# A change to a kernel

A Trainium2 kernel in raw Bass. Each change is traced through the code before it is run; then its result is given, and at the end why.

## The inputs

From the reference program:

~~~python
D_MODEL = 1024
BATCH = 1
SEQ = 1024
DEPTH = 1
DEC_BATCH = 8
DEC_SEQ = 8
PAST_LEN = 1024
PAGE_SIZE = 128
HEAD_DIM = 64
SSD_HEADS = 8
SSD_GROUPS = 2
SSD_STATE = 128
SSD_CONV = 4
SSD_CHUNK = 128
NSA_HEADS = 8
NSA_KV_HEADS = 2
CMP_BLOCK = 32
CMP_STRIDE = 16
CMP_HIDDEN = 256
SLC_BLOCK = 64
SLC_TOPN = 16
WINDOW = 512
REL_BUCKETS = 32
REL_MAX_DIST = 128
MEM_TOKENS = 256
MEM_HEADS = 4
D_FF = 2816
Q_BLOCK = 128
EPS = 1e-6
NEG = -1e30
SSD_INNER = SSD_HEADS * HEAD_DIM
NSA_INNER = NSA_HEADS * HEAD_DIM
MIX_WIDTH = SSD_INNER + NSA_INNER
SSD_CONV_DIM = SSD_INNER + 2 * SSD_GROUPS * SSD_STATE
KV_WIDTH = NSA_KV_HEADS * HEAD_DIM
NSA_GROUP = NSA_HEADS // NSA_KV_HEADS
MEM_INNER = MEM_HEADS * HEAD_DIM
IN_SPLITS = (SSD_INNER, SSD_CONV_DIM, SSD_HEADS, NSA_INNER, KV_WIDTH, KV_WIDTH, KV_WIDTH, KV_WIDTH, KV_WIDTH, KV_WIDTH, 3 * NSA_HEADS)
IN_COLS = sum(IN_SPLITS)
kernel_name = 'hymba_ssd_nsa_macaron_decode_step'
~~~

The reference program's inputs, by name, type and shape:

~~~text
x_prompt: float32 [1, 1024, 1024]
x_sample: float32 [8, 8, 1024]
cache_kv_cmp: float32 [1, 80, 128, 2, 2, 64]
cache_kv_slc: float32 [1, 80, 128, 2, 2, 64]
state_win_kv: float32 [1, 8, 512, 2, 2, 64]
state_ssd: float32 [1, 8, 8, 64, 128]
state_conv: float32 [1, 8, 3, 1024]
cache_mem_kv: float32 [1, 8, 256, 2, 4, 64]
page_table: int32 [8, 8]
mem_prompt: float32 [1, 256, 1024]
norm_ffn1: float32 [1, 1024]
w_ffn1_in: float32 [1, 1024, 5632]
w_ffn1_out: float32 [1, 2816, 1024]
norm_mix: float32 [1, 1024]
w_in: float32 [1, 1024, 2848]
conv_w: float32 [1, 4, 1024]
conv_b: float32 [1, 1024]
dt_bias: float32 [1, 8]
a_log: float32 [1, 8]
d_skip: float32 [1, 8]
norm_ssd_out: float32 [1, 512]
cmp_pos_k: float32 [1, 32, 64]
cmp_w1_k: float32 [1, 2048, 256]
cmp_w2_k: float32 [1, 256, 64]
cmp_pos_v: float32 [1, 32, 64]
cmp_w1_v: float32 [1, 2048, 256]
cmp_w2_v: float32 [1, 256, 64]
norm_nsa_out: float32 [1, 512]
w_out: float32 [1, 1024, 1024]
norm_mem_q: float32 [1, 1024]
norm_mem_kv: float32 [1, 1024]
w_mem_q: float32 [1, 1024, 256]
w_mem_kv: float32 [1, 1024, 512]
w_mem_out: float32 [1, 256, 1024]
norm_ffn2: float32 [1, 1024]
w_ffn2_in: float32 [1, 1024, 5632]
w_ffn2_out: float32 [1, 2816, 1024]
rel_bias: float32 [32, 8]
norm_final: float32 [1024]
~~~

## The kernel

This version passes the check below. Parts that the changes do not touch are left out, as marked.

~~~python
from contextlib import ExitStack
import numpy as np
import concourse.bass as bass
from concourse import mybir
F32 = mybir.dt.float32
BF16 = mybir.dt.bfloat16
F32R = mybir.dt.float32r
I32 = mybir.dt.int32
ALU = mybir.AluOpType
ACT = mybir.ActivationFunctionType
AX_X = mybir.AxisListType.X
P = 128
D_MODEL = 1024
SEQ = 1024
DEC_BATCH = 8
DEC_SEQ = 8
SAMPLE = DEC_BATCH * DEC_SEQ
KT = D_MODEL // P
GROUPS = 3
# ... lines 20 to 39 left out
class FusedNorm:
    def __init__(self, core, ctx, xT, gain, sets, h_hi, h_lo, tag, bank, pairs=None, arrivals=None,
                 gain_landed=None, summed_before=False):
        self.arrivals, self.gain_landed, self.summed_before = arrivals, gain_landed, summed_before
        self.core, self.xT, self.gain, self.h_hi, self.h_lo, self.bank = core, xT, gain, h_hi, h_lo, bank
        self.units = [(g, s) for g in range(GROUPS) for s in sets]
        self.per_group = sum(s[1] for s in sets)
        sb = lambda name, n: ctx.enter_context(core.nc.sbuf_tensor(f"{tag}_{name}", [P, n, TG], F32))
        self.sq, self.h = pairs or (sb("squares", 2), sb("normed", 2))
        self.rms, self.inv = sb("rms", 1), sb("inv_rms", 1)
        self.sq_ready, self.summed, self.rms_ready, self.inv_ready = map(
            core.sem, ("sq_ready", "sq_summed", "rms_ready", "inv_ready"))
# ... lines 52 to 139 left out
        self.core, self.bank, self.ones, self.sq, self.sums = core, bank, ones, squares, sums
# ... lines 141 to 168 left out
class FinalNorm:
    def __init__(self, core, xT, gain, running, rms, inv, store):
        self.core, self.xT, self.gain, self.running, self.store = core, xT, gain, running, store
        self.rms, self.inv = rms, inv
        self.rms_ready, self.inv_ready, self.y_ready, self.stored = map(
            core.sem, ("fin_rms_ready", "fin_inv_ready", "y_ready", "y_stored"))
    def roots(self, act, g):
# ... lines 176 to 178 left out
        act.activation(self.rms, self.running.bank(g)[:, :TG], ACT.Sqrt, bias=self.core.eps[:, 0:1]
                       ).then_inc(self.rms_ready, 1)
    def invert(self, dve, g):
        dve.wait_ge(self.rms_ready, g + 1)
        if g:
            dve.wait_ge(self.y_ready, g * KT)
        dve.reciprocal(self.inv, self.rms).then_inc(self.inv_ready, 1)
        dve.wait_ge(self.inv_ready, g + 1)
    def scale(self, dve, g, k):
        dve.scalar_tensor_tensor(self.xT[:, k, groups(g)], self.xT[:, k, groups(g)], self.gain[:, k:k + 1],
                                 self.inv, ALU.mult, ALU.mult).then_inc(self.y_ready, 1)
    def stores(self, sp):
        half = KT // 2
        for g in range(GROUPS):
            for part in range(2):
                sp.wait_ge(self.y_ready, g * KT + (part + 1) * half)
                sp.dma_start(self.store[:, part * half:(part + 1) * half, groups(g)],
                             self.xT[:, part * half:(part + 1) * half, groups(g)]).then_inc(self.stored, 16)
        sp.wait_ge(self.stored, 16 * 2 * GROUPS)
# ... lines 198 to 201 left out
HALVES, PARTS_OF_HALF, COLS = 2, 2, 272
HALF = PARTS_OF_HALF * COLS
K_PAIRS = KT // 2
# ... lines 205 to 212 left out
A11, A12, S1, S3, S2, S4, A22 = range(7)
# ... lines 214 to 217 left out
AS_WEIGHTS_COME = ("M1", "M2", "M5", "M7", "M6", "M3", "M4")
AS_BANKS_COME = ("M6", "M7", "M5", "M2", "M4", "M3", "M1")
UPPER_BANKS_FIRST = ("M5", "M6", "M7", "M1", "M2", "M4", "M3")
# ... lines 221 to 223 left out
def in_two_types(nc, stack, name, shape):
    place = (nc.sbuf_base + 63) // 64 * 64
# ... lines 226 to 233 stand in the diff
    acts = nc.dram_tensor(f"scratch_{tag}_act", (FT, P, HALVES * HALF), F32, kind="Internal").ap()
    bank = lambda n: bank_a[:, n, :] if n < 4 else bank_b[:, n - 4, :]
    order = [(u, m) for u in range(2) for m in UPPER_BANKS_FIRST]
    for u in range(2, U):
        late = [(u - 1, "M3"), (u - 1, "M4")] if u > 2 else []
        order += [(u, "M1"), (u, "M2")] + late + [(u, "M6"), (u, "M5"), (u, "M7")]
# ... lines 240 to 247 left out
    with ExitStack() as ctx:
        base = (nc.sbuf_base + 63) // 64 * 64
        place = base
        at = {}
        for name, size in (("h_hi", 2 * N * K_PAIRS * COLS), ("h_lo", 2 * N * K_PAIRS * COLS), ("raw", 2048),
                           ("w", N * 1024), ("sums", 2 * 2 * COLS), ("v", COLS), ("u22", COLS), ("prod", 2 * COLS),
                           ("b12", 2 * COLS), ("inv", 2 * HALF)):
            at[name] = place
            place += 4 * size
        ctx.enter_context(nc.sbuf_tensor(f"{tag}_arena", [P, (place - nc.sbuf_base + 3) // 4], F32))
        def tensor_at(name, shape, offset, dt=F32):
            return nc.alloc_sbuf_tensor_at(f"{tag}_{name}", shape, dt, offset=offset)
        operand = [P, PARTS_OF_HALF, N, K_PAIRS, COLS]
        h_hi, h_lo = (tensor_at(name, operand, at[name], F32R) for name in ("h_hi", "h_lo"))
        h_raw, squares_at = tensor_at("h_raw", operand, at["h_lo"]), tensor_at("h_squares", operand, at["h_hi"])
        raw = tensor_at("w_raw", [P, 4, K_PAIRS * P], at["raw"])
        w = tensor_at("w", [P, N, 2, K_PAIRS * P], at["w"], F32R)
        w_raw = tensor_at("w_sum", [P, N, 2, K_PAIRS * P], at["w"])
        sums = tensor_at("sums", [P, 2, HALVES, COLS], at["sums"])
        v, u22 = tensor_at("v", [P, COLS], at["v"]), tensor_at("u22", [P, COLS], at["u22"])
        prod = tensor_at("prod", [P, HALVES, COLS], at["prod"])
        b12 = tensor_at("b12", [P, 2, COLS], at["b12"])
        inv = tensor_at("inv", [P, HALVES * HALF], at["inv"])
        sq = squares_at[:, 1, 0:4, K_PAIRS - 1, :]
        def squares_of(j):
            if j == PREPS - 1:
                return [b12[:], sums[:, 1]]
            return [sums[:, 1], by_halves(inv[:])[:, :, 1, :]] if j == PREPS - 2 else [sq[:, 0:2], sq[:, 2:4]]
        def act_slot(g, op):
            hi, lo, fresh = (t[:, g, op].rearrange("p k c -> p (k c)") for t in (h_hi, h_lo, h_raw))
# ... lines 278 to 304 left out
        run_sq = tensor_at("run_squares", [P, 4, TG], at["h_hi"] + 4 * T1 * K_PAIRS * COLS)
        run_sums = tensor_at("run_sums", [P, 2, TG], at["h_hi"] + 4 * T1 * K_PAIRS * COLS + 4 * 4 * TG)
        fin_rows = tensor_at("fin_rows", [P, 2, TG], fin_at)
        scaled_x, b12_free, turned, sq_ready, sq_summed, rms_ready, inv_ready = map(
            core.sem, ("xg_ready", "b12_taken", "t_steps", "sq_ready", "sq_summed", "rms_ready", "inv_ready"))
# ... lines 310 to 315 stand in the diff
        gate_scaled, gate_done, gate_twice, prod_ready, act_stored = map(
            core.sem, ("gate_scaled", "gate_done", "gate_scaled_twice", "prod_ready", "act_stored"))
# ... lines 318 to 345 left out
        with nc.Block() as block:
            @block.sync
            def _(sp):
                def load_up(f, half):
                    if f and half == 0:
                        sp.wait_ge(w_ready, N * (f - 1) + S3 + 1)
# ... lines 352 to 354 left out
                    sp.dma_start(raw[:, half::2, :], w_in[f].rearrange("p (b c) -> p b c", b=4)[:, half::2, :]
                                 ).then_inc((up_landed, up_rest_landed)[half], 16)
                def load_first():
                    load_up(0, 0)
                    load_up(0, 1)
# ... lines 360 to 365 left out
                def load_down(i):
# ... lines 367 to 369 left out
                    if len(a.shape) == 3:
                        src = src.rearrange("p (s c) -> p s c", s=2)
# ... lines 372 to 379 stand in the diff
                for u in range(2, U - 1):
                    more = u % 2 == 0 and u // 2 + 1 < FT
# ... lines 382 to 424 left out
            def _(act):
                def round_w(f, a):
                    if a in (A11, A12, A22):
                        act.wait_ge(up_landed if a == A11 else up_rest_landed, 16 * (f + 1))
                    else:
                        act.wait_ge(s_made, (N - 2) * f + {S3: 1, S1: 2, S4: 4, S2: 5}[a])
                    if f:
                        act.wait_ge(m_ready, made_at[2 * f - 1, READ_BY[a]])
                    act.activation(w[:, a, 0, :], fresh(a), ACT.Copy).then_inc(w_hi_ready, 1)
                def square(j):
                    act.wait_ge(arrivals[j], 32)
# ... lines 436 to 443 left out
                def scale(j):
                    g, kp = divmod(j, K_PAIRS)
                    if arrivals is not None:
                        act.wait_ge(arrivals[j], 32)
                    act.wait_ge(turned, 4 * max(j - 1, OWN_SCALES))
                    src = x_block(xT, j)
                    by = lambda k: gain[:, k:k + 1]
                    act.activation(b12[:, j % 2, :], src[:, 0, 1, :], ACT.Copy, scale=by(kp))
                    act.activation(h_raw[:, g, B11, kp, :], src[:, 0, 0, :], ACT.Copy, scale=by(kp))
                    act.activation(h_raw[:, g, B21:B22 + 1, kp, :], src[:, 1, :, :], ACT.Copy, scale=by(kp + K_PAIRS)
                                   ).then_inc(scaled_x, 1)
                def round_h(j):
                    g, kp = divmod(j, K_PAIRS)
                    act.wait_ge(turned, 4 * (j + 1))
                    if not summed_before and j == PREPS - 1:
                        act.wait_ge(sq_summed, j - 1)
                    act.activation(h_hi[:, g, :, kp, :], h_raw[:, g, :, kp, :], ACT.Copy).then_inc(h_hi_ready, 1)
                def root(g):
                    act.wait_ge(sq_summed, (g + 1) * K_PAIRS)
                    if g == 0:
                        act.wait_ge(m_ready, N)
                    for h in range(HALVES):
                        act.activation(by_halves(inv[:])[:, h, g, :].rearrange("p (s c) -> p s c", s=2),
                                       bank_a[:, 2 * h:2 * h + 2, COLS:COLS + COLS // 2], ACT.Sqrt,
                                       bias=core.eps[:, 0:1]).then_inc(rms_ready, 1)
# ... lines 469 to 477 left out
                    act.activation(wide(weight_part(i, 0)), wide(weight_part(i, 2)), ACT.Copy).then_inc(k_hi_ready, 1)
                def first_copy(u):
# ... lines 480 to 492 stand in the diff
                    round_h(j)
                    if not summed_before and j >= 2:
                        square(j - 1)
                    if j + OWN_SCALES < PREPS:
                        scale(j + OWN_SCALES)
                    if j == K_PAIRS:
                        first_copy(0)
                        if not summed_before:
# ... lines 501 to 510 left out
                for u in range(2, U):
# ... lines 512 to 516 left out
                    act.activation(gate_view(u)[:, 0, :], p_bank[:, 0:COLS], ACT.Copy).then_inc(m1_copied, 1)
# ... lines 518 to 533 left out
                    act.activation(v[:], p_bank[:, 0:COLS], ACT.Copy).then_inc(v_copied, 1)
                    act.wait_ge(m_ready, made_at[u, "M5"])
                    act.wait_ge(prod_ready, 2 * u if u > 2 else 2)
                    act.activation(u22[:], r_bank[:, 0:COLS], ACT.Copy).then_inc(m5_copied, 1)
# ... lines 538 to 554 left out
            def _(pe):
                def steps(out, u, m, ks, first, last, chained=False):
                    a, b = PRODUCTS[m]
                    g = u % 2
                    for k in ks:
                        hi, lo = (w[:, a, part, k * P:(k + 1) * P] for part in range(2))
# ... lines 561 to 567 left out
                def square_sums(j):
                    kp = j % K_PAIRS
                    for n, of in enumerate(squares_of(j)):
                        pe.wait_ge(sq_ready, 2 * j + n + 1)
                        for b in range(4):
                            h, s = divmod(b, 2)
                            mm = pe.matmul(bank_a[:, b, COLS:COLS + COLS // 2], core.mean_model[:],
                                           of[:, h, s * (COLS // 2):(s + 1) * (COLS // 2)], start=False,
                                           stop=kp == K_PAIRS - 1 and n == 1, skip_group_check=True)
                    mm.then_inc(sq_summed, 1)
# ... lines 578 to 585 stand in the diff
                            square_sums(PREPS - 1)
                        pe.wait_ge(h_ready, u * K_PAIRS + kp + 1)
                        turns = AS_WEIGHTS_COME
                        if u and kp == 0:
                            turns = AS_BANKS_COME
                        elif last:
                            turns = UPPER_BANKS_FIRST
# ... lines 593 to 598 stand in the diff
                                else:
                                    pe.wait_ge(first_steps, added[m])
                                if m == "M2" and not summed_before:
                                    pe.wait_ge(rms_ready, HALVES)
                            if last and m == "M1" and not summed_before:
                                if u:
                                    pe.wait_ge(rms_ready, 2 * HALVES)
                                else:
                                    square_sums(K_PAIRS - 1)
# ... lines 608 to 676 left out
            def _(dve):
                def scale(j):
                    g, kp = divmod(j, K_PAIRS)
                    if arrivals is not None:
                        dve.wait_ge(arrivals[j], 32)
                        if j == 0:
                            dve.wait_ge(gain_landed, 16)
                    src = x_block(xT, j)
                    by = lambda k: gain[:, k:k + 1]
                    dve.tensor_scalar(h_raw[:, g, B11, kp, :], src[:, 0, 0, :], by(kp), None, ALU.mult)
                    dve.tensor_scalar(b12[:, j % 2, :], src[:, 0, 1, :], by(kp), None, ALU.mult)
                    dve.tensor_scalar(h_raw[:, g, B21:B22 + 1, kp, :], src[:, 1, :, :], by(kp + K_PAIRS), None, ALU.mult
                                      ).then_inc(scaled_x, 1)
                def turn(j):
                    g, kp = divmod(j, K_PAIRS)
                    at_ = lambda op: h_raw[:, g, op, kp, :]
                    extra = b12[:, j % 2, :]
                    dve.wait_ge(scaled_x, j + 1)
                    dve.tensor_tensor(at_(T1), extra, at_(B11), ALU.subtract).then_inc(turned, 1)
                    dve.tensor_tensor(at_(T3), at_(B22), extra, ALU.subtract).then_inc(turned, 1)
                    dve.wait_ge(turned, 4 * j + 1)
                    dve.tensor_tensor(at_(T2), at_(B22), at_(T1), ALU.subtract).then_inc(turned, 1)
                    dve.wait_ge(turned, 4 * j + 3)
                    dve.tensor_tensor(at_(T4), at_(B21), at_(T2), ALU.subtract).then_inc(turned, 1)
                def rest_h(j):
                    g, kp = divmod(j, K_PAIRS)
                    dve.wait_ge(h_hi_ready, j + 1)
                    dve.tensor_tensor(h_lo[:, g, :, kp, :], h_raw[:, g, :, kp, :], h_hi[:, g, :, kp, :].bitcast(F32),
                                      ALU.subtract).then_inc(h_ready, 1)
# ... lines 706 to 729 left out
                def first_unit(u, between):
# ... lines 731 to 743 left out
                    if u == 0 and not summed_before:
                        dve.wait_ge(rms_ready, HALVES)
# ... lines 746 to 776 left out
                def invert(g):
                    if summed_before:
                        dve.wait_ge(rms_ready, GROUPS)
                    else:
                        dve.wait_ge(rms_ready, (g + 1) * HALVES)
# ... lines 782 to 784 left out
                def c12(u):
                    dve.wait_ge(m_ready, made_at[u, "M3"])
                    dve.wait_ge(v_copied, u - 1)
                    dve.tensor_tensor(gate_view(u)[:, 1, :], v[:], unit_banks(u)[2][:, 0:COLS], ALU.add
# ... lines 789 to 793 left out
                def split_down(i):
                    dve.wait_ge(k_hi_ready, 2 * i + 2)
                    dve.tensor_tensor(wide(weight_part(i, 1)), wide(weight_part(i, 2)),
# ... lines 797 to 808 stand in the diff
                rest_w(0, S1)
# ... lines 810 to 818 stand in the diff
                    if j + 1 < PREPS:
                        turn(j + 1)
                    rest_h(j)
                    if j == K_PAIRS:
# ... lines 823 to 825 left out
                rest_w(1, A11)
# ... lines 827 to 905 left out
NAT, NAT_PIECE = 288, 144
# ... lines 907 to 910 left out
HEAD_DIM = 64
# ... lines 912 to 934 left out
    sb = lambda name, shape, dt=F32: core.ctx.enter_context(nc.sbuf_tensor(f"const_{name}", shape, dt))
    all_consts = sb("all", [P, CONSTS])
    core.ident, core.tri, core.tri_seq, core.same_seq, core.ones = (
        all_consts[:, i * P:(i + 1) * P] for i in range(5))
    core.seq_mask = all_consts[:, 5 * P:5 * P + DEC_BATCH]
    core.sees_cmp = all_consts[:, CONSTS - 1:]
    core.mean_model, core.mean_inner = sb("mean_model", [P, P]), sb("mean_inner", [P, P])
    core.eps = sb("eps", [P, 1])
    core.all_consts = all_consts
# ... lines 944 to 977 left out
    before = sum(sum(n) for n in UNITS_BEHIND[:c]) + sum(UNITS_BEHIND[c][:place])
# ... lines 979 to 982 left out
def scan_and_compress_stage(core, i, o, nat, dt, dta, xc, y, proj, scratch, kc, vc, n_pool, v_stored):
# ... lines 984 to 987 left out
    with ExitStack() as ctx:
        sb = lambda name, shape, dt=F32: ctx.enter_context(nc.sbuf_tensor(f"ssd_{name}", shape, dt))
        ps = lambda name, n: ctx.enter_context(nc.psum_tensor(f"ssd_{name}_ps", [P, n], F32))
# ... lines 991 to 1017 left out
        half = DEC_BATCH // 2
# ... lines 1019 to 1423 left out
NSA_HEADS, KV_GROUPS, GROUP_HEADS = 8, 2, 4
# ... lines 1425 to 1441 left out
MEM_TOKENS, MEM_HEADS = 256, 4
MT = MEM_TOKENS // P
MI = MEM_HEADS * HEAD_DIM
# ... lines 1445 to 1448 left out
def mix_stage(core, x, gain, sums_in, h_hi, h_lo, i, o, nat, dt, dta, xc, y, rows, store, tail, x_spill, spilled, rows_stored,
# ... lines 1450 to 1459 left out
    with ExitStack() as ctx:
        sb = lambda name, shape, dt=F32: ctx.enter_context(nc.sbuf_tensor(f"mix_{name}", shape, dt))
        raw = sb("w_raw", [P, 2, KT * NAT_PIECE])
# ... lines 1463 to 1469 left out
        ps = ctx.enter_context(nc.psum_tensor("mix_ps", [P, R, 512], F32))
# ... lines 1471 to 1502 left out
        with nc.Block() as block:
# ... lines 1504 to 1563 left out
            def _(pe):
# ... lines 1565 to 1567 left out
                for d, (n, u) in enumerate(order):
# ... lines 1569 to 1586 left out
                    for k in range(KT):
                        hi, lo = weight(w_hi, n, k), weight(w_lo, n, k)
# ... lines 1589 to 1789 left out
def prompt_nsa_stage(core, nat, kc, vc, proj, rows_dram, o_t, spare, spare_r, sample):
# ... lines 1791 to 1796 left out
    NB = 3
    with ExitStack() as ctx:
        sb = lambda name, shape, dt=F32: ctx.enter_context(nc.sbuf_tensor(f"pn_{name}", shape, dt))
        ps = lambda name, n: ctx.enter_context(nc.psum_tensor(f"pn_{name}_ps", [P, n, 512], F32))
# ... lines 1801 to 1810 left out
        prob = sb("prob", [P, NB, 1024])
        neg_max = sb("neg_max", [P, 2, 2])
        sums, rec = sb("sums", [P, NB, 2]), sb("rec", [P, NB, 2])
        half = SLOTS * 4 * P
        own_probt = sb("prob_t", [P, half])
        probt = [a.rearrange("p (n g r t) -> p n g r t", n=SLOTS, g=KV_GROUPS, r=2)
# ... lines 1817 to 1823 left out
        after = half + H * cmp_width
# ... lines 1825 to 1830 left out
        s_ps, t_ps, o_ps = ps("s", 4), ps("t", 2), ps("o", 2)
# ... lines 1832 to 1887 left out
        with nc.Block() as block:
# ... lines 1889 to 1959 left out
            def _(pe):
# ... lines 1961 to 2013 left out
                def turn(u):
                    b, n = units[u][3], len(key_tiles(u))
                    pe.wait_ge(scaled, u + 1)
                    if u:
                        wait_first_copy(pe, u - 1)
                    for m in range(min(n, 4)):
                        mm = pe.transpose(t_ps[:, 0, m * P:(m + 1) * P], prob[:, u % NB, m * P:(m + 1) * P],
                                          core.ident[:])
                    mm.then_inc(t_first, 1)
                    if not has_rest[u]:
                        return
                    if u:
                        pe.wait_ge(pt_act, act_copies[u])
                    for m in range(4, n):
                        mm = pe.transpose(t_ps[:, 1, (m - 4) * P:(m - 3) * P], prob[:, u % NB, m * P:(m + 1) * P],
                                          core.ident[:])
                    if b:
                        mm = pe.transpose(t_ps[:N_CMP, 1, P:2 * P], prob[:, u % NB, 5 * P:5 * P + N_CMP],
                                          core.ident[:])
                    mm.then_inc(t_rest, 1)
# ... lines 2034 to 2156 left out
            def _(dve):
# ... lines 2158 to 2176 left out
                def scale(u):
                    i, g, r, b = units[u]
                    h, w = g * GROUP_HEADS + r, len(key_tiles(u)) * P
                    mine = prob[:, u % NB]
                    dve.wait_ge(p_ready, u + 1)
                    dve.reciprocal(rec[:, u % NB, 0:1 + b], sums[:, u % NB, 0:1 + b]).then_inc(rec_ready, 1)
                    dve.wait_ge(rec_ready, u + 1)
                    m = dve.tensor_scalar(mine[:, 0:w], mine[:, 0:w], rec[:, u % NB, 0:1], gates[:, i, h, 1 + b:2 + b],
                                          ALU.mult, ALU.mult)
                    if b:
                        own = mine[:, 5 * P:5 * P + N_CMP]
                        m = dve.tensor_scalar(own, own, rec[:, u % NB, 1:2], gates[:, i, h, 0:1], ALU.mult, ALU.mult)
                    m.then_inc(scaled, 1)
# ... lines 2190 to 2198 left out
                def rest_table(n):
                    source, hi, lo, _, _ = tables[n]
# ... lines 2201 to 2245 left out
PAGE_SLOTS = 3
class SampleInputs:
    def __init__(self, core, ctx, nat, proj, rows_dram, rules, page_table, gates_dram, slc_pages, win_kv, n_pool):
        self.slc_pages, self.win_kv, self.n_pool = slc_pages, win_kv, n_pool
        self.core, self.nat, self.proj, self.rows_dram = core, nat, proj, rows_dram
        self.rules, self.page_table, self.gates_dram = rules, page_table, gates_dram
        sb = lambda name, shape, dt=F32: ctx.enter_context(core.nc.sbuf_tensor(f"sn_{name}", shape, dt))
# ... lines 2253 to 2264 left out
        self.win_rows = core.nc.alloc_sbuf_tensor_at("sn_win_kv", [P, PAGE_SLOTS, 2, 2 * WINDOW], F32,
                                                     offset=place + PAGE_SLOTS * page_size)
# ... lines 2267 to 2274 left out
    def load_first(self, queue, b2):
        queue.wait_ge(self.table_landed, 16)
        self.load_past(queue, 0, b2, self.pages[:, 0], self.win_rows[:, 0])
    def sigmoid(self, act):
        act.activation(self.gate_nat[:], self.nat[:NEW, TOK_TILES - 1, 264:288], ACT.Sigmoid).then_inc(self.gate_done, 1)
    def load(self, pool):
# ... lines 2281 to 2290 left out
        half = NSA_HEADS * DEC_SEQ
# ... lines 2292 to 2312 left out
def sample_nsa_stage(core, nat, kc, vc, given, slc_pages, win_kv, mixed, inner_gain, first_inv, spare, n_pool, x_back):
# ... lines 2314 to 2316 left out
    with ExitStack() as ctx:
        sb = lambda name, shape, dt=F32: ctx.enter_context(nc.sbuf_tensor(f"sn_{name}", shape, dt))
        ps = lambda name, n: ctx.enter_context(nc.psum_tensor(f"sn_{name}_ps", [P, n, 512], F32))
# ... lines 2320 to 2338 left out
        PW = PAST + NEW + WINDOW + NEW + N_CMP
        W0, C0 = PAST + NEW, PAST + NEW + WINDOW + NEW
        probs, probt = sb("prob", [P, 2, PW]), sb("prob_t", [P, 16, P])
        sq, square_sum, rms = sb("squares", [P, 2, TG]), sb("square_sums", [P, 2, TG]), sb("rms", [P, 2, TG])
        s_ps, t_ps, o_ps, m_ps = ps("s", 4), ps("t", 2), ps("o", 1), ps("m", 1)
        o_t = mixed[:, 4:8, :]
        squared, summed, mean_ready, rms_ready, inv_ready = map(
# ... lines 2346 to 2357 left out
        with nc.Block() as block:
# ... lines 2359 to 2387 left out
            def _(act):
# ... lines 2389 to 2397 left out
                def exp(bt):
                    prob, neg_max, sums = (a[:, bt % 2] for a in (probs, maxes, all_sums))
# ... lines 2400 to 2426 left out
            def _(pe):
# ... lines 2428 to 2484 left out
                for bt in range(PAIRS):
                    prob = probs[:, bt % 2]
# ... lines 2487 to 2534 left out
            def _(dve):
# ... lines 2536 to 2581 left out
                for bt in range(PAIRS):
                    prob, sums, total, mix = (a[:, bt % 2] for a in (probs, all_sums, totals, mixes))
# ... lines 2584 to 2590 left out
                    dve.tensor_scalar(prob[:, 0:W0], prob[:, 0:W0], mix[:, 0:1], None, ALU.mult).then_inc(scaled, 1)
# ... lines 2592 to 2595 left out
                    for n in range(1, 4, 2):
# ... lines 2597 to 2602 left out
                        else:
                            dve.tensor_copy(probt[:NEW, 12:14, :].rearrange("p a c -> p (a c)"),
                                            t_ps[:NEW, 1, 0:2 * P])
                            dve.tensor_copy(probt[:N_CMP, 14, :], t_ps[:N_CMP, 1, 2 * P:3 * P]).then_inc(pt_dve, 1)
                    if bt + 1 < PAIRS:
                        maxima(bt + 1)
                for part in range(2):
                    dve.wait_ge(rms_ready, part + 1)
# ... lines 2611 to 2624 left out
PADQ = 32
OUT_SETS = [("m", 2), ("m", 3), ("x", 0), ("m", 4), ("m", 5), ("x", 1), ("x", 2)]
OUT_TURNS = [("o", 0, n) for n in range(KT)] + [("o", 1, n) for n in range(KT)] + [("q", 0, m) for m in range(MT)] + \
# ... lines 2628 to 2634 stand in the diff
    turn_of = {t: d for d, t in enumerate(OUT_TURNS)}
    bank_of_set = {s: n % 2 for n, s in enumerate(OUT_SETS)}
# ... lines 2637 to 2645 left out
    direct = ("y", 2)
    square_at = [(s, k) for s in square_sets for k in range(size_of[s[0]])]
# ... lines 2648 to 2653 stand in the diff
        rms, inv_x = sb("rms", [P, 2, TG]), sb("inv_rms_x", [P, 2, TG])
        qp = sb("q_padded", [P, MT, DEC_BATCH, PADQ])
        neg_max, sums, rec = sb("neg_max", [P, 2, 4]), sb("sums", [P, 2, 4]), sb("rec", [P, 2, 4])
        s_ps = ctx.enter_context(nc.psum_tensor("tail_s_ps", [P, R, 512], F32))
        t_ps, o_ps, late_ps = down[:, 0:2, :], down[:, 3, :], down[:, 2, :]
        free, free_r = (t[:].rearrange("p a n c -> p (a n c)") for t in (w_raw, w))
        part_of = lambda first, size: free[:, first:first + size]
# ... lines 2661 to 2669 stand in the diff
        wq_landed, wm_landed, k_landed, v_landed, kvs_landed = map(
            core.sem, ("w_mem_q_landed", "w_mem_out_landed", "mem_k_landed", "mem_v_landed", "mem_sample_landed"))
        late_returned = core.sem("late_returned")
        pack_landed = [core.sem(f"pack_landed_{g}") for g in range(GROUPS)]
# ... lines 2674 to 2676 left out
        sq_ready, sq_summed, sq_added, set_summed, rms_ready, inv_ready, inv_x_ready = map(
            core.sem, ("sq_ready", "sq_summed", "sq_added", "set_summed", "rms_ready", "inv_ready", "inv_x_ready"))
# ... lines 2679 to 2688 left out
        def out_cols(u):
            if u < prompt_units:
                return slice(u * P, (u + 1) * P)
            half = SAMPLE // 2
            return slice(SEQ + (u - prompt_units) * half, SEQ + (u - prompt_units + 1) * half)
        def out_tile(u):
            n = out_cols(u)
            half = o_ps[:, (u % 2) * MT * P:(u % 2 + 1) * MT * P]
# ... lines 2697 to 2701 left out
        with nc.Block() as block:
            @block.sync
            def _(sp):
                for n in range(KT):
                    sp.dma_start(w_raw[:, 1, n, :], i["w_out"][n]).then_inc(w_landed[n], 16)
                sp.dma_start(x[:, EARLY_BACK:, :], x_spill[:, EARLY_BACK:, :]).then_inc(late_returned, 16)
                for m in range(MT):
                    sp.dma_start(wq_raw[:, 1, m, :], i["w_mem_q"][m]).then_inc(wq_landed, 16)
                def pack(g):
                    sp.wait_ge(taken, turn_of["q", g, MT - 1] + 1)
                    for part in range(2):
                        for n in range(MEM_HEADS):
                            rows = slice((n % 2) * HEAD_DIM, (n % 2 + 1) * HEAD_DIM)
                            half = slice(part * HEAD_DIM, (part + 1) * HEAD_DIM)
# ... lines 2716 to 2719 left out
                for part in range(2):
                    for n in range(MEM_HEADS):
                        rows = slice((n % 2) * HEAD_DIM, (n % 2 + 1) * HEAD_DIM)
                        half = slice(part * HEAD_DIM, (part + 1) * HEAD_DIM)
                        sp.dma_start(k_raw[half, n, :], kt_p[rows, n // 2, :]).then_inc(k_landed, 16)
                sp.dma_start(v, v_p).then_inc(v_landed, 16)
                pack(1)
                pack(2)
                sp.wait_ge(ps_ready, len(OUT_TURNS))
# ... lines 2729 to 2734 stand in the diff
                def add_up(s):
                    first, adds = first_square[s], adds_first[s]
# ... lines 2737 to 2751 left out
                for m in range(MT):
                    pool.tensor_copy(qp[:, m, :, 0:DEC_SEQ], kept[:, 4 + m, SEQ:TOKENS].rearrange(
                        "p (b t) -> p b t", t=DEC_SEQ)).then_inc(pad_ready, 1)
# ... lines 2755 to 2757 left out
            def _(act):
# ... lines 2759 to 2773 left out
                def split_w(n):
                    act.wait_ge(w_landed[n], 16)
                    act.activation(w[:, 0, n, :], w_raw[:, 1, n, :], ACT.Copy).then_inc(w_hi, 1)
                def roots(s):
# ... lines 2778 to 2785 left out
                    act.activation(rms[:, place % 2, :], t_ps[:, bank_of_set[s], 0:TG], ACT.Sqrt,
                                   bias=core.eps[:, 0:1]).then_inc(rms_ready, 1)
# ... lines 2788 to 2833 left out
                act.wait_ge(wq_landed, 16 * MT)
# ... lines 2835 to 2859 left out
                round_q(1)
                for u in range(units):
# ... lines 2862 to 2868 stand in the diff
                    if u:
                        round_o(u - 1)
# ... lines 2871 to 2883 left out
            def _(dve):
# ... lines 2885 to 2888 left out
                def invert_m(vset):
                    dve.wait_ge(rms_ready, place_of_set["m", vset] + 1)
                    dve.wait_ge(h_ready, 4 * (vset - 1))
                    dve.reciprocal(inv[:, vset % 2, :], rms[:, place_of_set["m", vset] % 2, :]).then_inc(inv_ready, 1)
                def rest_m(j):
# ... lines 2894 to 2896 left out
                    dve.tensor_tensor(lo[at], h[:, j % 2, :], hi[at].bitcast(F32), ALU.subtract).then_inc(lo_m, 1)
                def normed(vset):
# ... lines 2899 to 2901 left out
                    for k in range(4):
# ... lines 2903 to 2905 left out
                        dve.scalar_tensor_tensor(h[:, j % 2, :], kept[:, t, groups(g)], inner_gain[:, t:t + 1],
                                                 inv[:, vset % 2, :], ALU.mult, ALU.mult).then_inc(h_ready, 1)
# ... lines 2908 to 2944 left out
                def scale(u):
                    dve.wait_ge(p_ready, u + 1)
                    dve.reciprocal(rec[:, u % 2, :], sums[:, u % 2, :]).then_inc(rec_ready, 1)
                    dve.wait_ge(rec_ready, u + 1)
                    dve.tensor_tensor(prob[:, u % 2], prob[:, u % 2],
                                      rec[:, u % 2, :].rearrange("p (n o) -> p n o", o=1).to_broadcast(
                                          [P, 4, MEM_TOKENS]), ALU.mult).then_inc(scaled, 1)
# ... lines 2952 to 3014 left out
                scale(0)
                keep_q(2)
                maxima(1)
                rest_q(1)
                for u in range(units):
# ... lines 3020 to 3026 stand in the diff
                    for g, n in MEM_OUT_SLOTS.get(u, ())[0:1]:
                        add_late(g, n)
# ... lines 3029 to 3048 left out
            def _(pe):
# ... lines 3050 to 3055 left out
                def set_sum(s, bank):
                    n = pool_sets.index(s)
                    pe.wait_ge(sq_added, adds_first[s] + size_of[s[0]] - 1)
                    if s in place_of_set and place_of_set[s] >= 2:
                        pe.wait_ge(rms_ready, place_of_set[s] - 1)
# ... lines 3061 to 3107 left out
                def scores(u):
                    if u < 2:
                        pe.wait_ge(taken, turn_of["q", u + 1, MT - 1] + 1)
# ... lines 3111 to 3113 left out
                    if u == prompt_units:
                        pe.wait_ge(kvs_landed, 16)
                        pe.wait_ge(pad_ready, 1 + MT)
                    if u < prompt_units:
                        pe.wait_ge(q_lo, ((u + 1) * P - 1) // TG + 1)
                    for n in range(4):
                        at = score_at(u, n)
                        if u < prompt_units:
                            turn = hi[:, n, u * P:(u + 1) * P]
# ... lines 3123 to 3130 left out
                def values(u):
# ... lines 3132 to 3135 left out
                    at = o_ps[:, (u % 2) * MT * P:(u % 2 + 1) * MT * P]
                    for pair in range(MEM_HEADS // 2):
                        heads = (2 * pair, 2 * pair + 1)
                        if u < prompt_units:
                            for m in range(MT):
# ... lines 3141 to 3147 stand in the diff
                            c = pair * P + n * DEC_SEQ
                            for m in range(MT):
# ... lines 3150 to 3156 stand in the diff
                out(0, (2,))
                root_sum("m", 2)
# ... lines 3159 to 3184 left out
                pe.wait_ge(rms_ready, len(OUT_SETS))
# ... lines 3186 to 3218 left out
GAINS = ("norm_ffn1", "norm_mix", "norm_mem_q", "norm_mem_kv", "norm_ffn2", "norm_final")
# ... lines 3220 to 3222 left out
def trunk(nc, i, o):
    with ExitStack() as ctx:
        core = Core(nc, ctx)
        sb = lambda stack, name, shape, dt=F32: stack.enter_context(nc.sbuf_tensor(name, shape, dt))
# ... lines 3227 to 3232 left out
        gain = {name: gains[:, n, :] for n, name in enumerate(GAINS)}
# ... lines 3234 to 3236 left out
        win_copied, gains_landed, rest_landed = (
            nc.alloc_semaphore(name=name) for name in ("window_rows_copied", "gains_landed", "rest_landed"))
        x_landed = [nc.alloc_semaphore(name=f"x_landed_{j}") for j in range(PREPS)]
        def first_loads(sp, load_weights):
            sp.dma_start(gains[:], i["gains"]).then_inc(gains_landed, 16)
            for j in range(PREPS):
                for half in range(2):
                    sp.dma_start(x_block(x, j)[:, half], x_block(i["x"], j)[:, half]).then_inc(x_landed[j], 16)
# ... lines 3245 to 3248 left out
        x_spilled, x_returned, rows_stored, v_stored = (
            nc.alloc_semaphore(name=name) for name in (
                "x_spilled", "x_returned", "rows_stored", "v_rows_stored"))
# ... lines 3252 to 3257 stand in the diff
                with ExitStack() as c1:
                    ffn_stage(core, x, gain["norm_ffn1"], i["w_ffn1_in"], i["w_ffn1_out"], "ffn1",
                              gate_up, banks(c1, "ffn1_down"), first_loads, x_landed, gains_landed)
# ... lines 3261 to 3264 left out
                dt, dta = (nc.alloc_sbuf_tensor_at(name, [P, TOK_TILES, SSD_HEADS], F32, offset=STEPS_PLACE + n * 288)
# ... lines 3266 to 3283 left out
            def x_back(sp):
                sp.dma_start(x[:, 0:EARLY_BACK, :], x_spill[:, 0:EARLY_BACK, :]).then_inc(x_returned, 16)
# ... lines 3286 to 3294 left out
            core.clear_sems()
            c1.close()
# ... lines 3297 to 3306 stand in the diff
def lay_tiles(w):
    k = w.shape[0] // P
# ... lines 3309 to 3320 left out
def kernel(x_prompt, x_sample, cache_kv_cmp, cache_kv_slc, state_win_kv, state_ssd, state_conv, cache_mem_kv,
# ... lines 3322 to 3339 left out
    mem_v = mem_kv[:, :, 1].reshape(DEC_BATCH, MT, P, MI).transpose(2, 0, 1, 3)
# ... lines 3341 to 3396 left out
    mem_v = r["mem_v"].transpose(1, 0, 2).reshape(MEM_TOKENS, MEM_HEADS, HEAD_DIM)
# ... lines 3398 to 3410 left out
~~~

## The check

Each version is built for the chip and then run in the instruction-level simulator with its race detector on. The run must end, and the outputs must be finite and agree with the reference within bounds. A version can fail by a data race, a semaphore race, a deadlock, NaN or inf, wrong values, a read of memory that it has not written, or a refusal by the build. The simulator fills memory that was never written with NaN and refuses most reads of bytes that still belong to an earlier tile.

## Change 1, to the kernel above

~~~diff
--- before.py
+++ after.py
@@ -226,8 +226,9 @@
     size = 4 * int(np.prod(shape[1:]))
     stack.enter_context(nc.sbuf_tensor(f"{name}_arena", [P, (place + size - nc.sbuf_base) // 4], F32))
     return [nc.alloc_sbuf_tensor_at(f"{name}{end}", shape, dt, offset=place) for end, dt in (("", F32), ("_r", F32R))]
+RAW_TILES = 4 * 2 * 2 * 7 * K_PAIRS * COLS
 def ffn_stage(core, xT, gain, w_in, w_out, tag, bank_a, bank_b, first_loads=None, arrivals=None,
-              gain_landed=None, summed_before=False, final=None):
+              gain_landed=None, summed_before=False, final=None, first_landed=None):
     nc = core.nc
     U = FT * PARTS_OF_HALF
     N = len(PRODUCTS)
@@ -310,6 +311,8 @@
         h_hi_ready, h_ready, pads_ready = map(core.sem, ("h_hi_ready", "h_ready", "pads_ready"))
         up_landed, up_rest_landed, s_made, w_hi_ready, w_ready = map(
             core.sem, ("up_landed", "up_rest_landed", "s_made", "w_hi_ready", "w_ready"))
+        if first_landed is not None:
+            up_landed, up_rest_landed = first_landed
         m_ready, first_steps, first_m1 = map(core.sem, ("m_ready", "first_steps", "first_m1_copied"))
         m1_copied, v_copied, m5_copied = map(core.sem, ("m1_copied", "v_copied", "m5_copied"))
         c11_done, c12_done, c22_done = map(core.sem, ("c11_done", "c12_done", "c22_done"))
@@ -372,8 +375,6 @@
                     sp.dma_start(a, src).then_inc(sem, 16)
                 if first_loads is not None:
                     first_loads(sp, load_first)
-                else:
-                    load_first()
                 load_up(1, 0)
                 load_up(1, 1)
                 store(0)
@@ -480,13 +481,18 @@
                     act.wait_ge(m_ready, made_at[u, "M1"])
                     act.activation(gate_view(u)[:, 0, :], bank(0)[:, 0:COLS], ACT.Copy).then_inc(first_m1, 1)
                 if summed_before:
+                    for a in (A11, A12):
+                        round_w(0, a)
+                    round_h(0)
                     for g in range(GROUPS):
                         act.activation(inv[:, dn_cols(g)], bank_b[:, g, 0:WIDTHS[g]], ACT.Sqrt,
                                        bias=core.eps[:, 0:1]).then_inc(rms_ready, 1)
                 else:
                     square(0)
-                round_h(0)
-                for a in (A11, A12, S1, S3, S2, S4, A22):
+                    round_h(0)
+                    for a in (A11, A12):
+                        round_w(0, a)
+                for a in (S1, S3, S2, S4, A22):
                     round_w(0, a)
                 scale(OWN_SCALES)
                 for j in range(1, PREPS):
@@ -578,8 +584,6 @@
                 number = {m: n for n, m in enumerate(PRODUCTS)}
                 added = {m: n + 1 for m, n in {"M6": 0, "M7": 1, "M5": 3, "M2": 4, "M4": 5, "M3": 6}.items()}
                 for u in range(2):
-                    if u == 0 and summed_before:
-                        pe.wait_ge(rms_ready, GROUPS)
                     for kp in every:
                         last = kp == K_PAIRS - 1
                         if not summed_before and u and last:
@@ -593,6 +597,8 @@
                         for m in turns:
                             if u == 0 and kp == 0:
                                 pe.wait_ge(w_ready, PRODUCTS[m][0] + 1)
+                                if m == "M5" and summed_before:
+                                    pe.wait_ge(rms_ready, GROUPS)
                             if u and kp == 0:
                                 if m == "M1":
                                     pe.wait_ge(first_m1, 1)
@@ -797,12 +803,12 @@
                                       wide(weight_part(i, 0)).bitcast(F32), ALU.subtract).then_inc(k_ready, 1)
                 scale(0)
                 turn(0)
-                if arrivals is None:
-                    scale(1)
-                    turn(1)
-                rest_h(0)
+                if arrivals is not None:
+                    rest_h(0)
                 rest_w(0, A11)
                 combine(0, 0)
+                if arrivals is None:
+                    rest_h(0)
                 rest_w(0, A12)
                 for n in (1, 2):
                     combine(0, n)
@@ -810,9 +816,8 @@
                 combine(0, 3)
                 rest_w(0, S3)
                 combine(0, 4)
-                if arrivals is not None:
-                    scale(1)
-                    turn(1)
+                scale(1)
+                turn(1)
                 for a in (S2, S4, A22):
                     rest_w(0, a)
                 for j in range(1, PREPS):
@@ -2628,7 +2633,7 @@
     [("o", 2, n) for n in range(KT)] + [("q", 1, m) for m in range(MT)] + [("q", 2, m) for m in range(MT)]
 MEM_OUT_SLOTS = {4: ((0, 0), (0, 1), (0, 2)), 5: ((0, 3), (0, 4), (0, 5)), 6: ((0, 6), (0, 7)),
                  7: ((1, 0), (1, 1), (1, 2)), 8: ((1, 3), (1, 4), (1, 5)), 9: ((1, 6), (1, 7))}
-def tail_stage(core, x, kept, lo, i, gain, inner_gain, inv, down, x_spill, x_returned, kt_p, v_p):
+def tail_stage(core, x, kept, lo, i, gain, inner_gain, inv, down, x_spill, x_returned, kt_p, v_p, next_raw, next_landed):
     nc = core.nc
     units, prompt_units = MEM_UNITS, SEQ // P
     R = 4
@@ -2648,6 +2653,7 @@
     with ExitStack() as ctx:
         sb = lambda name, shape, dt=F32: ctx.enter_context(nc.sbuf_tensor(f"tail_{name}", shape, dt))
         hi = sb("hi", [P, KT, TP], F32R)
+        next_at = (next_raw - (nc.sbuf_base + 63) // 64 * 64) // 4
         w_raw, w = in_two_types(nc, ctx, "tail_w_out", [P, 2, KT, KT * P])
         wq_raw, wq = in_two_types(nc, ctx, "tail_w_mem", [P, 2, MT, KT * P])
         sq, h, acc = sb("squares", [P, 2, TG]), sb("normed", [P, 2, TG]), sb("square_sums", [P, 2, TG])
@@ -2661,9 +2667,11 @@
         kvs = part_of(0, 8192).rearrange("p (b j m) -> p b j m", b=DEC_BATCH, j=4)
         k_hi, k_lo, k_raw = (t[:, at:at + 1024].rearrange("p (h m) -> p h m", h=MEM_HEADS)
                              for t, at in ((free_r, 8192), (free_r, 9216), (free, 9216)))
-        v = part_of(10240, 512).rearrange("p (m c) -> p m c", m=MT)
-        prob = part_of(10752, 2048).rearrange("p (s n m) -> p s n m", s=2, n=4)
-        probt = part_of(12800, 2048).rearrange("p (s n m) -> p s n m", s=2, n=8)
+        prob = part_of(10240, 2048).rearrange("p (s n m) -> p s n m", s=2, n=4)
+        v = part_of(12288, 512).rearrange("p (m c) -> p m c", m=MT)
+        next_tiles = part_of(next_at, 2048).rearrange("p (b c) -> p b c", b=4)
+        own_probt = sb("prob_t", [P, 8 * P])
+        probt = [a.rearrange("p (n m) -> p n m", n=8) for a in (part_of(next_at + 2048, 8 * P), own_probt[:])]
         wm, wm_raw = (t[:].rearrange("p a m c -> p a (m c)") for t in (wq, wq_raw))
         o_hi, o_lo = hi[:, 4:6, :], hi[:, 6:8, :]
         w_landed = [core.sem(f"w_out_landed_{n}") for n in range(KT)]
@@ -2729,6 +2737,9 @@
                 sp.dma_start(wm_raw[:, 1].rearrange("p (n c) -> p n c", n=KT),
                              i["w_mem_out"].rearrange("n p c -> p n c")).then_inc(wm_landed, 16)
                 sp.dma_start(kvs, i["mem_kv_sample"]).then_inc(kvs_landed, 16)
+                for half in range(2):
+                    sp.dma_start(next_tiles[:, half::2, :], i["w_ffn2_in"][0].rearrange("p (b c) -> p b c", b=4)[:, half::2, :]
+                                 ).then_inc(next_landed[half], 16)
             @block.gpsimd
             def _(pool):
                 pool.memset(qp[:], 0.0).then_inc(pad_ready, 1)
@@ -2862,7 +2873,7 @@
                     act.wait_ge(t_ready, 2 * u + 1)
                     if u >= 2:
                         act.wait_ge(pv_ready, u - 1)
-                    act.activation(probt[:, u % 2, 0:4, :].rearrange("p a c -> p (a c)"), t_ps[:, 0, :], ACT.Copy
+                    act.activation(probt[u % 2][:, 0:4, :].rearrange("p a c -> p (a c)"), t_ps[:, 0, :], ACT.Copy
                                    ).then_inc(pt_act, 1)
                     if u + 2 < units:
                         exp(u + 2)
@@ -3020,7 +3031,7 @@
                     dve.wait_ge(t_ready, 2 * u + 2)
                     if u >= 2:
                         dve.wait_ge(pv_ready, u - 1)
-                    dve.tensor_copy(probt[:, u % 2, 4:8, :].rearrange("p a c -> p (a c)"), t_ps[:, 1, :]
+                    dve.tensor_copy(probt[u % 2][:, 4:8, :].rearrange("p a c -> p (a c)"), t_ps[:, 1, :]
                                     ).then_inc(pt_dve, 1)
                     if u + 1 < units:
                         scale(u + 1)
@@ -3141,7 +3152,7 @@
                                 for j in heads:
                                     mm = pe.matmul(at[head_rows(j), pair * P:(pair + 1) * P],
                                                    v[:, m, j * HEAD_DIM:(j + 1) * HEAD_DIM],
-                                                   probt[:, u % 2, 2 * j + m, :], start=m == 0, stop=m == MT - 1)
+                                                   probt[u % 2][:, 2 * j + m, :], start=m == 0, stop=m == MT - 1)
                             continue
                         for n in range(4):
                             b = (u - prompt_units) * 4 + n
@@ -3150,7 +3161,7 @@
                                 for j in heads:
                                     mm = pe.matmul(at[head_rows(j), c:c + DEC_SEQ],
                                                    kvs[:, b, 2 + m, j * HEAD_DIM:(j + 1) * HEAD_DIM],
-                                                   probt[:, u % 2, 2 * n + m, j * PADQ:j * PADQ + DEC_SEQ],
+                                                   probt[u % 2][:, 2 * n + m, j * PADQ:j * PADQ + DEC_SEQ],
                                                    start=m == 0, stop=m == MT - 1)
                     mm.then_inc(pv_ready, 1)
                 out(0, (0, 1))
@@ -3252,6 +3263,8 @@
         x_spill = nc.dram_tensor("scratch_x", (P, KT, TP), F32, kind="Internal").ap()
         banks = lambda stack, name: stack.enter_context(nc.psum_tensor(name, [P, 4, 512], F32))
         xc = x[:].rearrange("p k t -> p (k t)")[:, 0:XBC * TOKENS].rearrange("p (i t) -> p i t", t=TOKENS)
+        next_raw = (nc.sbuf_base + 63) // 64 * 64 + RAW_TILES
+        next_landed = [nc.alloc_semaphore(name=f"next_weights_landed_{half}") for half in range(2)]
         with ExitStack() as c:
             with ExitStack() as held:
                 gate_up = banks(held, "ffn1_gate_up")
@@ -3297,10 +3310,10 @@
             late = ctx.enter_context(ExitStack())
             down = banks(late, "ffn2_down")
             tail_stage(core, x, mixed, mixed_r, i, gain["norm_mem_q"], inner_gains, first_inv, down, x_spill, x_returned,
-                        o["mem_kt"], o["mem_v"])
+                        o["mem_kt"], o["mem_v"], next_raw, next_landed)
             core.clear_sems()
         ffn_stage(core, x, gain["norm_ffn2"], i["w_ffn2_in"], i["w_ffn2_out"], "ffn2",
-                  banks(late, "ffn2_gate_up"), down, summed_before=True, final=(gain["norm_final"], o["y"]))
+                  banks(late, "ffn2_gate_up"), down, summed_before=True, final=(gain["norm_final"], o["y"]), first_landed=next_landed)
 def lay_tokens(*parts):
     t = np.concatenate([a.reshape(-1, a.shape[-1]) for a in parts])
     return np.ascontiguousarray(t.T.reshape(-1, P, t.shape[0]).transpose(1, 0, 2))
~~~

### Trace

1. The hunks in order.
 - `RAW_TILES = 4 * 2 * 2 * 7 * K_PAIRS * COLS`, and `ffn_stage` gains `first_landed`.
 - `up_landed, up_rest_landed = first_landed` replaces two semaphores.
 - SP: the `else: load_first()` is removed.
 - ACT: with `summed_before`, A11, A12 and `round_h(0)` come before the Sqrts.
 - PE: `wait_ge(rms_ready, GROUPS)` moves from the head of unit 0 to M5 at kp 0.
 - DVE: `rest_h(0)`, `scale(1)` and `turn(1)` move for `arrivals is None`.
 - Tail: `next_at`; `prob` to 10240, `v` to 12288, `next_tiles` of 2048, `probt` as a list of two (one in `free`, one a new tensor).
 - Tail SP: two DMAs of `w_ffn2_in[0]` into `next_tiles`, incrementing `next_landed[half]`.
 - Tail ACT, DVE, PE: `probt` indexing.
 - Trunk: `next_raw`, two semaphores, and the arguments.

2. Address of `raw` in the second FFN. There `base = (nc.sbuf_base + 63) // 64 * 64`, and `raw` follows h_hi and h_lo, each `4 * 2 * N * K_PAIRS * COLS` bytes with N = 7. The sum is 4·2·2·7·4·272 = 121856 bytes, which is `RAW_TILES`. `next_raw` takes `nc.sbuf_base` in trunk after x and the gains. Does the base at the ffn2 call equal that one? The same expression serves the ffn1 call inside `with ExitStack() as c`, and ffn2 is called after `with` closes, so context-managed tensors have been released. The semaphores take no SBUF. Later lines (3265 `alloc_sbuf_tensor_at` with an offset) are explicit places. The base agrees on the printed lines.

3. Place in the tail. `next_at = (next_raw - aligned base after hi) // 4` is computed directly before `in_two_types`, whose `place` is the same expression, so `free` starts at that address. `free` has 2·8·1024 = 16384 words. From `next_raw`, the tail's earlier allocations are subtracted: `hi` is 8·TP words (TP near 1088, so about 34816 bytes), plus whatever trunk holds, such as `mixed`/`mixed_r`. With `hi`, `mixed` and `mixed_r` (34816 each) below, the difference is 121856 − 104448 = 17408 bytes, or 4352 words; with only `hi` and one other it is 52224 bytes, or 13056 words. `mixed_r` may alias `mixed` as the two types, or be the separate `lo`. The layout suggests next_tiles after `v` at 12800: 13056 + 2048 + 1024 = 16128, below 16384. That fits with a margin. The intent matches: `probt` of 12800..14848 gives way to about 13056..16128. Allocations are left out of the print, so the exact value is not settled, but an odd value would break slicing at build rather than quietly.

4. kvs 0..8192, k_hi 8192..9216, k_lo and k_raw 9216..10240, prob 10240..12288, v 12288..12800, next_tiles about 13056..15104, probt[0] about 15104..16128. They are disjoint. `probt[1]` is 8·128 words = 4 KiB in its own tensor. Is there room? The tail holds hi, two w_out types (64 KiB), two w_mem types (16 KiB), squares, normed and others; the total cannot be formed from the printed lines, and the growth is 4 KiB.

5. Who used the bytes of `free` before the new DMA? `w_raw` and `w` alias the w_out weights: `w_raw[:, 1, n]` is words 8192..16384 (SP DMA destination), read by ACT `split_w` and by DVE for the low part. The PE reads `w` through both halves until the last `out` turn. The SP has `sp.wait_ge(ps_ready, len(OUT_TURNS))` before the `wm_raw` and `kvs` DMAs, and before that `pack(2)` waits `taken >= turn_of["q", 2, MT-1] + 1`. `ps_ready` reaching every turn means all matmuls of the "o" turns, which read w_lo in words 8192..16384, are complete. The new DMAs come after on the same queue, and the waits precede their issue. `v` was loaded earlier at 10240 and now at 12288: `sp.dma_start(v, v_p)` follows `pack(0)`, after the "q",0 turn, yet OUT_TURNS has ("o",2,n) turns after ("q",0,m).

6. Question: does the v DMA, or prob, land in weights still needed by ("o", 2, n)? Old v sat at words 10240..10752 and k_raw at 9216..10240, in part 1 (lo) tiles n = 1 and 2. New v at 12288..12800 lies in tile n = 4 of part 1. The o,2 turns use lo weights of all n. Old v on n = 2 has the same exposure as new v on n = 4, unless a wait frees them progressively. Lines 2716–2719 carry the first wait, left out: SP issues the k DMAs after it. `kt_p` loading into k_raw (tile 1) needs o,2,1 finished. A wait like `ps_ready >= turn_of["o", 2, KT-1] + 1` would cover all; one for `("o", 2, 2)` would not. `pack(0)` itself waits on `taken` for "q",0, which precedes "o",2. PE `scores(u)` for u = 0 waits `taken >= turn_of["q", 1, MT-1] + 1`, after all o,2 turns. So the order of `prob` writes by exp(0), after scores(0), is safe: o,2 precedes q,1 on PE.

7. For v and k the wait lies in the left-out lines; a wait that admits k_raw, tile 1, and v, tile 2, is most naturally on all of o,2. That line cannot be decided here; it stays open with small weight.

8. `prob` at 10240..12288 took old v's place and most of old prob; its first writer is exp after scores. No other name covers it.

9. Life of next_tiles until ffn2. Nothing else in the tail writes `next_tiles` after the SP wait. The two DMAs are unawaited in the tail, and `core.clear_sems()` follows. `next_landed` comes from `nc.alloc_semaphore` like `x_landed`, not `core.sem`, so it is not cleared. ffn2 reads A11 after `up_landed >= 16`, A12 and A22 after `up_rest_landed >= 16`, and `load_up(1, half)` then makes 32. The values start at 0 and match `16 * (f + 1)`. But do the ffn2 tensors write over `raw` before the landing? `load_up(1, …)` writes it only after `w_ready >= S3 + 1` for half 0, which itself follows round_w of A11.

10. Does `load_up(1, 1)` wait similarly for f = 1? Lines 352–354 are unchanged and gate on `w_ready` or similar, fed by reads of the first tile, so the first DMA has landed.

11. ACT order in ffn2: round_w(0, A11) waits up_landed; A12 waits up_rest; `round_h(0)` waits `turned >= 4`. DVE: scale(0), turn(0), rest_w(0, A11) (needs w_hi A11), combine(0, 0), then rest_h(0) (needs h_hi 1), rest_w A12. ACT's Sqrts need PE sums from the earlier stage, already made. S1/S3 rounds need s_made from combine. No cycle: DVE reaches h_hi after ACT has done A11, A12 and round_h(0). ACT `scale(OWN_SCALES)` waits `turned >= 4 * max(OWN_SCALES - 1, OWN_SCALES)`, 4·2 if OWN_SCALES = 2, met by turn(1), which now comes after combine(0, 4) as on the arrivals path. ACT issues that scale after round_w A22; the rounds of S1, S3, S2 and S4 before it need s_made up to 5, met by combine(0, 4). DVE turn(1) precedes rest_w(S2).

12. The arrivals path: ACT order becomes round_h(0), A11, A12, then the rest, identical to before.

13. PE: Sqrts read `bank_b[:, g]`, g 0..2, that is banks 4..6 holding sums in ffn2. Unit 0 at kp 0 goes in order M1, M2, M5, M7, M6, M3, M4 with the wait at M5. Which bank do M1 and M2 write? `bank(0)` is M1's (`first_copy`). If a product's number is its bank, M1 to M4 use `bank_a`, M5 to M7 use `bank_b`. The wait sits at M5, before M7 and M6; M3 and M4 follow. All of `bank_b` is guarded. `bank_a` is `ffn2_gate_up`, and the sums sit in `down`: disjoint banks.

14. Is the Sqrt into `inv` in any clash with the earlier b12 or squares use? With `summed_before`, `squares_of` is unused. `invert` on DVE waits rms_ready ≥ GROUPS. ACT's `inv` address is separate from `raw`.

15. probt uses: u = 0 and 2 share the words of probt[0] in `free`, guarded by `pv_ready >= u - 1`; shapes `[P, 8, P]` slice alike. The first write to probt[0] follows scores, after the o turns. `to_broadcast` shapes of prob unchanged.

16. The riskiest new access is the pair of DMAs into `next_tiles`, closed by `sp.wait_ge(ps_ready, len(OUT_TURNS))` and by the ffn2 waits on `next_landed`. DVE and ACT reads of `w_raw` for splitting precede the PE turns that count in `ps_ready`. Remaining doubt is v's new tile and the space of 4 KiB. The forecast is a pass.

Verdict before the run: it passes the check (chance of passing: 72 in 100).

### Result

The version read memory that it had not written, or went out of bounds.

~~~text
RuntimeError: Attempt to read data for sbuf tensor ffn2_w_raw_24200 (id: 170) accessed memory that's potentially conflicting with
  - tail_w_out_21694 (line 228, 
~~~

## Trying a fix

The message, cut after "(line 228, ", says that a read through `ffn2_w_raw` met bytes belonging to `tail_w_out`; 228 belongs to the allocation in `in_two_types`. The tail fills `next_tiles = part_of(next_at, 2048)`, a view of `w_raw`, so both DMAs write under that tensor. The second FFN then makes its own `raw` over those bytes, and change 1 removes the `load_first()` that used to write through it. The first read, most likely by `round_w(0, A11)`, therefore finds the earlier owner even when the addresses agree; `next_landed` orders the data but does not change the owner. The repair must give writer and reader one tensor. Allocating it at `next_raw` in `trunk` and passing it to both keeps the early load. `probt[0]` is written and read through one view and needs nothing.

~~~diff
--- before.py
+++ after.py
@@ -229,5 +229,5 @@
 RAW_TILES = 4 * 2 * 2 * 7 * K_PAIRS * COLS
 def ffn_stage(core, xT, gain, w_in, w_out, tag, bank_a, bank_b, first_loads=None, arrivals=None,
-              gain_landed=None, summed_before=False, final=None, first_landed=None):
+              gain_landed=None, summed_before=False, final=None, first_landed=None, first_raw=None):
     nc = core.nc
     U = FT * PARTS_OF_HALF
@@ -262,5 +262,5 @@
         h_hi, h_lo = (tensor_at(name, operand, at[name], F32R) for name in ("h_hi", "h_lo"))
         h_raw, squares_at = tensor_at("h_raw", operand, at["h_lo"]), tensor_at("h_squares", operand, at["h_hi"])
-        raw = tensor_at("w_raw", [P, 4, K_PAIRS * P], at["raw"])
+        raw = first_raw if first_raw is not None else tensor_at("w_raw", [P, 4, K_PAIRS * P], at["raw"])
         w = tensor_at("w", [P, N, 2, K_PAIRS * P], at["w"], F32R)
         w_raw = tensor_at("w_sum", [P, N, 2, K_PAIRS * P], at["w"])
@@ -2634,5 +2634,6 @@
 MEM_OUT_SLOTS = {4: ((0, 0), (0, 1), (0, 2)), 5: ((0, 3), (0, 4), (0, 5)), 6: ((0, 6), (0, 7)),
                  7: ((1, 0), (1, 1), (1, 2)), 8: ((1, 3), (1, 4), (1, 5)), 9: ((1, 6), (1, 7))}
-def tail_stage(core, x, kept, lo, i, gain, inner_gain, inv, down, x_spill, x_returned, kt_p, v_p, next_raw, next_landed):
+def tail_stage(core, x, kept, lo, i, gain, inner_gain, inv, down, x_spill, x_returned, kt_p, v_p, next_raw, next_landed,
+               next_tiles):
     nc = core.nc
     units, prompt_units = MEM_UNITS, SEQ // P
@@ -2670,5 +2671,4 @@
         prob = part_of(10240, 2048).rearrange("p (s n m) -> p s n m", s=2, n=4)
         v = part_of(12288, 512).rearrange("p (m c) -> p m c", m=MT)
-        next_tiles = part_of(next_at, 2048).rearrange("p (b c) -> p b c", b=4)
         own_probt = sb("prob_t", [P, 8 * P])
         probt = [a.rearrange("p (n m) -> p n m", n=8) for a in (part_of(next_at + 2048, 8 * P), own_probt[:])]
@@ -3310,9 +3310,11 @@
             late = ctx.enter_context(ExitStack())
             down = banks(late, "ffn2_down")
+            next_tiles = nc.alloc_sbuf_tensor_at("ffn2_first_w_raw", [P, 4, K_PAIRS * P], F32, offset=next_raw)
             tail_stage(core, x, mixed, mixed_r, i, gain["norm_mem_q"], inner_gains, first_inv, down, x_spill, x_returned,
-                        o["mem_kt"], o["mem_v"], next_raw, next_landed)
+                        o["mem_kt"], o["mem_v"], next_raw, next_landed, next_tiles)
             core.clear_sems()
         ffn_stage(core, x, gain["norm_ffn2"], i["w_ffn2_in"], i["w_ffn2_out"], "ffn2",
-                  banks(late, "ffn2_gate_up"), down, summed_before=True, final=(gain["norm_final"], o["y"]), first_landed=next_landed)
+                  banks(late, "ffn2_gate_up"), down, summed_before=True, final=(gain["norm_final"], o["y"]), first_landed=next_landed,
+                  first_raw=next_tiles)
 def lay_tokens(*parts):
     t = np.concatenate([a.reshape(-1, a.shape[-1]) for a in parts])
~~~

The two tail DMAs now write the tensor that the second FFN reads, so its 2048 words per partition have one owner. `load_up(1, …)` also uses it, and the first FFN keeps its own `raw`. The count of bytes is unchanged. The remaining risk is that left-out allocations make `next_raw` differ from the later `at["raw"]`, or place `next_at` over `v`; the run would then show a race or another ownership conflict. A pass is more likely. Chance of passing: 81 in 100.

The patched version passed the check.

The pass confirms the ownership rule and that `next_raw` serves both stages in this build. As far as the printed lines show, where `next_raw` equals the second FFN's `at["raw"]`, the program does the same as before: addresses, DMAs and waits are unchanged, so the patch satisfies the check by sharing one tensor rather than mending data or order. It gives up nothing of the change. Naming `round_w(0, A11)` as the first read rests on left-out lines. The patched version was not run on a chip.

## Why change 1 failed

The deciding rule is the check's: most reads of bytes that still belong to an earlier tile are refused. Before the change, `load_first()` wrote the region through the second FFN's own `raw` before anything read it, so the tail's earlier use of those bytes did not matter.

A chip has no tensor names. `RAW_TILES` equals the two h buffers in the arena, and `round_w` waits on the landing semaphores, so, if the two bases agree as they do on the printed lines, the right bytes would be there and only the checker objects. The left-out lines of `trunk` could still hold an allocation that moves the base.

The trace in hindsight. Step 9 missed the deciding question. It asks "do the ffn2 tensors write over `raw` before the landing?" and settles only the semaphores and later writers. It did not ask through which tensor the reader reaches the bytes. Step 2 had found the addresses equal on the printed lines, and that was taken as enough, though the check's own wording, printed above the change, forbids such a read.

Step 16 named the right DMAs as the riskiest access but wrongly called them closed, on ordering alone, and so its list of remaining doubts lacked the one that decided.

Step 3 was too sure that an odd value of `next_at` would break slicing at build: a positive value that is too small slices without an error and puts `next_tiles` over `v` or `prob`. It left the exact `next_at` open, and steps 6 and 7 left open the wait before the k and v DMAs; the patched version keeps the same `next_at`, `prob`, `v` and `probt` places, and it passed.

To carry over. When a load is moved into an earlier stage that reaches the bytes through its own tensor, check that the later stage reads through the tensor that was written; equal addresses and correct waits do not satisfy this checker.
